# A change to a kernel

A Trainium2 kernel in raw Bass. Each change is traced through the code before it is run; then its result is given, and at the end why.

## The inputs

From the reference program:

~~~python
D_MODEL = 1024
BATCH = 1
SEQ = 256
DEPTH = 2
N_MIXERS = 2
N_RET_LAYERS = (DEPTH + 1) // 2
N_MLA_LAYERS = DEPTH // 2
MIX_WIDTH = D_MODEL
MEM_LEN = 256
MEM_HEADS = 4
MEM_HEAD_DIM = 64
MEM_WIDTH = MEM_HEADS * MEM_HEAD_DIM
TOK_WIDTH = MIX_WIDTH - MEM_WIDTH
RET_HEADS = 6
RET_DK = 128
RET_DV = TOK_WIDTH // RET_HEADS
RET_CHUNK = 128
RET_IN = 4 * TOK_WIDTH + MEM_WIDTH
MLA_HEADS = 6
MLA_NOPE = 64
MLA_ROPE = 32
MLA_DV = TOK_WIDTH // MLA_HEADS
MLA_Q_RANK = 256
MLA_KV_RANK = 128
MLA_IN = MLA_Q_RANK + MLA_KV_RANK + MLA_ROPE + MEM_WIDTH
MLA_SCALE = (MLA_NOPE + MLA_ROPE) ** -0.5
Q_BLOCK = 128
D_FF = 2816
FFN_RES_WEIGHT = 0.5
ROPE_THETA = 10000.0
NORM_EPS = 1e-6
MIX_WIDTH_2 = D_MODEL
ATTN_HEADS = 8
ATTN_HEAD_DIM = 64
ATTN_DIM = ATTN_HEADS * ATTN_HEAD_DIM
CONV_DIM = D_MODEL // 4
CONV_WIDTH = 3
POOL_WINDOWS = (2, 4, 8, 16)
N_POOL_GROUPS = len(POOL_WINDOWS)
POOL_DIM = D_MODEL // 4
POOL_GD = POOL_DIM // N_POOL_GROUPS
RMS_EPS = 1e-6
def setup_inputs(seed=0):
    out = dict(first_inputs(seed))
    for name, value in second_inputs(seed + 1).items():
        if name != "x":
            out[name + "_2"] = value
    return out
def setup_inputs(seed=0):
    import zlib
    import numpy as np
    out = dict(_drawn_inputs(seed))
    spreads = {}
    factors = {'mem_norm': 6.028,
     'ret_head_norm': 7.554,
     'mla_q_norm': 4.536,
     'mla_kv_norm': 3.075,
     'pool_scale_2': 3.431}
    for name, (base, spread) in spreads.items():
        noise = np.random.default_rng([zlib.crc32(name.encode()), seed]).standard_normal(out[name].shape)
        drawn = base * np.exp(spread * noise) if base else spread * noise
        out[name] = __import__('jax').numpy.asarray(drawn.astype(out[name].dtype))
    for name, factor in factors.items():
        out[name] = (out[name] * factor).astype(out[name].dtype)
    return out
~~~

## The kernel

This version passes the check below. Parts that the changes do not touch are left out, as marked.

~~~python
import math
from contextlib import ExitStack
import numpy as np
import concourse.bass as bass
from concourse import mybir
P = 128
S = 256
T = S // P
D = 1024
KD = D // P
FF = 2816
SLOT = 2048
# ... lines 13 to 27 left out
CONST = {}
_at = 0
for _name, _width in (("ident", P), ("ones", P), ("tri", P),
                      ("negmask", CAUSAL), ("addmask", CAUSAL), ("poolrc", 2 * S),
                      ("invret", 1), ("sign", 1), ("invmla", 16),
# ... lines 33 to 44 left out
BIG = 11264
WARM = (3, 2, 6)
def constants():
# ... lines 48 to 67 left out
    put("sign", np.where(np.arange(P) < 64, -1.0, 1.0))
    put("invmla", np.tile(inv(ROPE), (P, 1)))
    return c
def build(nc, ins, out):
# ... lines 72 to 74 left out
    with ctx:
        sb = lambda name, shape, dt=f32: ctx.enter_context(nc.sbuf_tensor(name, shape, dt))
        ps = lambda name, n: ctx.enter_context(nc.psum_tensor(name, [P, n], f32))
        sem = lambda name: ctx.enter_context(nc.semaphore(name))
# ... lines 79 to 102 left out
        trig = sb("trig", [P, 2, S + 2 * 16])
        lgd = sb("lgd", [P, 2 * HEADS_R])
        big = sb("big", [P, BIG])
        cst = lambda name: const[:, CONST[name][0]:CONST[name][1]]
        ident = cst("ident")
        class Area:
            def __init__(self):
                self.at = 0
            def take(self, *shape):
                n = int(np.prod(shape))
                v = big[:, self.at:self.at + n]
                self.at += n
                assert self.at <= BIG
                if len(shape) == 2:
                    v = v.rearrange("p (a b) -> p a b", a=shape[0])
                if len(shape) == 3:
                    v = v.rearrange("p (a b c) -> p a b c", a=shape[0], b=shape[1])
                return v
        ar = Area()
        decay = ar.take(HEADS_R, 2 * S)
        r_q, r_k = ar.take(HEADS_R, S), ar.take(HEADS_R, S)
        r_v, r_g = ar.take(T, TOK), ar.take(T, TOK)
        r_sc = ar.take(2, 2 * S)
        ar_soft = ar.at
        qm_T = ar.take(2, S)
        prob = r_sc
# ... lines 129 to 136 stand in the diff
        am = Area()
        q_nat = am.take(T, HEADS_M * QKW)
        kv_nat = am.take(T, HEADS_M * (NOPE + DV))
        k_nat = am.take(T, HEADS_M * QKW)
        mq_T, mk2_T = am.take(HEADS_M, S), am.take(HEADS_M, S)
        c_nat = am.take(T, QR + KVR)
        kr = am.take(T, ROPE)
        rt = am.take(4, HEADS_M * 16)
        assert am.at <= ar_soft
        prob_T = upd[:, :].rearrange("p (a b) -> p a b", a=2)
        as_ = Area()
        s_q, s_k = as_.take(4, S), as_.take(4, S)
        s_v = as_.take(T, AH * AD)
        gate_b, gate_c, conv_h, pool_p = (as_.take(2, S) for _ in range(4))
        z_abs = as_.take(2, CAUSAL)
        z_ln = as_.take(2, CAUSAL)
        z_lk = as_.take(2, CAUSAL)
        z_a = as_.take(2, CAUSAL)
        conv_u, conv_y = as_.take(2, S), as_.take(2, S)
        pool_a, pool_b, pool_c, pool_e = (as_.take(2, S) for _ in range(4))
# ... lines 157 to 180 left out
        early = (mid[0:2], mid[2:4], [bank6, bank7])
        late = tuple([b[:, :] for b in pair] for pair in ((bank0, bank1), (bank6, bank7), (bank6, bank7)))
        raw_in = [sem(f"raw_in{r}") for r in range(RING)]
        hi_ready, lo_ready = sem("hi_ready"), sem("lo_ready")
        slot_done, first_half = sem("slot_done"), sem("first_half")
        silu_half, prod_half = sem("silu_half"), sem("prod_half")
        silu_done, prod_done = sem("silu_done"), sem("prod_done")
        act_hi_done, act_lo_done, act_turned = sem("act_hi_done"), sem("act_lo_done"), sem("act_turned")
        down_done = sem("down_done")
        square, update = sem("square"), sem("update")
        post_ss, post_rs, x_new = sem("post_ss"), sem("post_rs"), sem("x_new")
        post_sq = sem("post_sq")
        diag_ready, row_mm, row_ready = sem("diag_ready"), sem("row_mm"), sem("row_ready")
        gate_side_out, gate_summed, up_side_out, up_out = (sem(n) for n in ("gate_side_out", "gate_summed", "up_side_out", "up_out"))
        gate_out, gate_scaled, trig_scaled = sem("gate_out"), sem("gate_scaled"), sem("trig_scaled")
        pre_ss, pre_rs, pre_xn = sem("pre_ss"), sem("pre_rs"), sem("pre_xn")
        turned, h_hi_done, h_lo_done = sem("turned"), sem("h_hi_done"), sem("h_lo_done")
        const_in, x_in, small_in = sem("const_in"), sem("x_in"), sem("small_in")
        ident_in, mem_in = sem("ident_in"), [sem("mem_in0"), sem("mem_in1")]
        w0_half_in, w0_half_hi, w0_half_lo, half_set = sem("w0_half_in"), sem("w0_half_hi"), sem("w0_half_lo"), sem("half_set")
# ... lines 201 to 207 stand in the diff
        g_scaled = sem("g_scaled")
        r_scores, r_decayed, r_out, r_copied = sem("r_scores"), sem("r_decayed"), sem("r_out"), sem("r_copied")
        r_var, r_rs_ready, r_mix = sem("r_var"), sem("r_rs_ready"), sem("r_mix")
        m_turned, m_hi_done, m_lo_done = sem("m_turned"), sem("m_hi_done"), sem("m_lo_done")
        a_scores, a_max, a_exp, a_norm = sem("a_scores"), sem("a_max"), sem("a_exp"), sem("a_norm")
        a_turned, a_probT, a_out, a_hi, a_lo = (sem(n) for n in ("a_turned", "a_probT", "a_out", "a_hi", "a_lo"))
        c_ss, c_rs, c_xn = sem("c_ss"), sem("c_rs"), sem("c_xn")
        c_turned, c_hi_done, c_lo_done = sem("c_turned"), sem("c_hi_done"), sem("c_lo_done")
        uq_mm, uq_out, ukv_mm, ukv_out = sem("uq_mm"), sem("uq_out"), sem("ukv_mm"), sem("ukv_out")
        qk_ready, qk_turned, qk_T = sem("qk_ready"), sem("qk_turned"), sem("qk_T")
        s_z, s_abs, s_ln, s_lk = sem("s_z"), sem("s_abs"), sem("s_ln"), sem("s_lk")
        s_cs, s_min, s_exp, s_out, s_hi, s_lo = (sem(n) for n in ("s_cs", "s_min", "s_exp", "s_out", "s_hi", "s_lo"))
        conv_done, conv_hi, conv_lo = sem("conv_done"), sem("conv_hi"), sem("conv_lo")
        pool_d, pool_mm, pool_hi, pool_lo = sem("pool_d"), sem("pool_mm"), sem("pool_hi"), sem("pool_lo")
        pool_w_zero = sem("pool_w_zero")
        warm_set = sem("warm_set")
        mem_gain_in, mem_gain_mm = sem("mem_gain_in"), sem("mem_gain_mm")
        low_begun, low_mid = sem("low_begun"), sem("low_mid")
        block = ctx.enter_context(nc.Block())
        first_slot, n = [], N_MEM
# ... lines 228 to 367 left out
        def _(pe):
            mm, tr = nc.tensor.matmul, nc.tensor.transpose
            def take(n, at=None):
                pe.wait_ge(lo_ready, (n if at is None else at) + 1)
# ... lines 372 to 397 left out
            def gemm_rows_into(n, o, t, k_tiles, width, c0, n_cols, hi, lo):
                r = n % RING
                for i, k in enumerate(k_tiles):
                    c = i * width + c0
                    ts = slice(t * P, (t + 1) * P)
                    first, end = i == 0, i == len(k_tiles) - 1
                    mm(o, hi[:, k, ts], w_hi[:, r, c:c + n_cols], start=first, stop=False)
# ... lines 405 to 447 left out
            def first_slots(p, n, banks, hi=h_hi, lo=h_lo, second=lambda: None):
# ... lines 449 to 476 left out
                second()
# ... lines 478 to 480 left out
            def spread_scale(u):
                pe.wait_ge(diag_ready, ROWS_BEFORE[u] + 1)
                for t in range(T):
                    last = mm(row_bank[:, t * P:(t + 1) * P], cst("ones"), row_diag[:, t, :], start=True, stop=True)
                last.then_inc(row_mm, 1)
            def down_of(n, k0, t, hi, lo, first, end, halves=range(2)):
                r, ts = n % RING, slice(t * P, (t + 1) * P)
                for j in range(2):
                    for part, (a, w) in enumerate(((hi, w_hi), (hi, w_lo), (lo, w_hi))):
                        for c in halves:
                            last = mm(down[t][:, c * 512:(c + 1) * 512], a[:, k0 + j, ts],
                                      w[:, r, j * D + c * 512:j * D + (c + 1) * 512],
                                      start=(first and j == 0 and part == 0), stop=(end and j == 1 and part == 2))
                return last
            def gemm_down(n, k0, first, at=None, second=lambda: None):
                take(n, at)
                for t in range(T):
                    if t == T - 1:
                        second()
                    last = down_of(n, k0, t, m_hi, m_lo, first, False)
# ... lines 501 to 555 left out
                if 0 <= i - 3 < len(heads):
                    head_out(heads[i - 3], banks)
            def pair_scores(heads):
                for a, _, _, _, _ in heads:
                    wait(pe, a_exp, 2 * (a - 1))
                for t in range(T):
                    for a, q, k, _, _ in heads:
                        last = mm(early[0][a % 2][:, t * S:(t + 1) * S], q[:, t * P:(t + 1) * P], k, start=True, stop=True)
                        if t == T - 1:
                            last.then_inc(a_scores, 1)
            def pair_out_mem(heads):
                for a, _, _, _, _ in heads:
                    pe.wait_ge(a_probT, a + 1)
                    wait(pe, a_lo, a - 1)
                for kt in range(2):
                    for a, _, _, value, (o0, o1) in heads:
                        last = mm(early[2][a % 2][o0:o1, 0:S], value(kt), prob_T[:, a % 2, kt * S:(kt + 1) * S], start=(kt == 0), stop=(kt == 1))
                        if kt == 1:
                            last.then_inc(a_out, 1)
            def mem_step(heads, i):
                first, second = heads[0:2], heads[2:4]
# ... lines 577 to 586 stand in the diff
                        prob_turn(head)
                if i == 6:
                    pair_out_mem(second)
            def ret_step(h):
                if h < HEADS_R:
                    pe.wait_ge(roped, 3 + h // 2 + 1)
                    wait(pe, r_decayed, h - 1)
                    for s in range(2):
                        last = mm(mid[h % 2][:, s * S:(s + 1) * S], r_k[:, h, s * P:(s + 1) * P], r_q[:, h, :], start=True, stop=True)
                    last.then_inc(r_scores, 1)
                if h:
                    g = h - 1
                    pe.wait_ge(r_decayed, g + 1)
                    wait(pe, r_copied, g - 1)
                    for t in range(T):
                        for s in range(2):
                            last = mm(mid[2 + g % 2][:, t * P:(t + 1) * P], r_sc[:, g % 2, s * S + t * P:s * S + (t + 1) * P],
                                      r_v[:, s, g * DV:(g + 1) * DV], start=(s == 0), stop=(s == 1))
                    last.then_inc(r_out, 1)
            def turn_pair(p):
                pe.wait_ge(r_mix, p + 1)
# ... lines 608 to 651 left out
            for u, kind in enumerate(SUBLAYERS):
                b = first_slot[u]
                if kind == "ffn":
                    e, g0, g1 = CHUNKS * ffns, (CHUNKS - 1) * ffns, (CHUNKS - 2) * ffns
                    first_slots(u + 1, b, gemm_bank, second=lambda: pe.wait_ge(evac, evacs[0]))
# ... lines 657 to 776 left out
                else:
# ... lines 778 to 787 left out
                    def pair_sums(s):
# ... lines 789 to 791 left out
                        tri, ones = cst("tri"), cst("ones")
# ... lines 793 to 843 left out
                def second():
# ... lines 845 to 860 left out
                else:
                    gemm_down(b, 2 * WO_ORDER[kind][0], True, second=second)
# ... lines 863 to 874 left out
                gemm_down(b + 1, 2 * WO_ORDER[kind][1], False, second=second_of_next)
# ... lines 876 to 880 left out
        def _(sc):
            act_fn = nc.scalar.activation
            link = linker(sc, act_link)
            def square_sum(src, dst, s, scale, bias):
                junk_free()
                act_fn(junk[:, 0:src.shape[1]], src, ACT.Square, scale=scale, accum_out=dst).then_inc(square, 1)
                squares[0] += 1
                junk_free()
                act_fn(dst, dst, ACT.Copy, bias=bias).then_inc(s, 1)
            def both_halves(parts, dst, s):
                junk_free()
                act_fn(dst, parts[1], ACT.Identity, bias=parts[0]).then_inc(s, 1)
# ... lines 893 to 895 left out
            def high(n, at=None, base=None, width=SLOT):
# ... lines 897 to 905 left out
                act_fn(w_hi[:, r, 0:width], raw[:, r, 0:width], ACT.Copy).then_inc(hi_ready, 1)
# ... lines 907 to 916 left out
            def row_copy():
                rows[0] += 1
                sc.wait_ge(row_mm, rows[0])
                act_fn(row_scale[:, :], row_bank, ACT.Copy).then_inc(row_ready, 1)
            rows = [0]
            def pre_high_half(p, t, c):
                dst = m_hi if p == 0 else h_hi
                sc.wait_ge(turned, 4 * p + 2 * t + c + 1)
                act_fn(dst[:, 4 * c:4 * c + 4, t * P:(t + 1) * P],
# ... lines 926 to 929 left out
            def first_high(c):
                sc.wait_ge((w0_half_in, raw_in[0])[c], 16)
                h = slice(c * SLOT // 2, (c + 1) * SLOT // 2)
                act_fn(w_hi[:, 0, h], raw[:, 0, h], ACT.Copy).then_inc((w0_half_hi, hi_ready)[c], 1)
            def post_half(u, t, c):
# ... lines 935 to 941 left out
                act_fn(junk[:, c * 512:(c + 1) * 512], down[t][:, c * 512:(c + 1) * 512], ACT.Square, scale=D ** -0.5 / half,
                       accum_out=parts[c]).then_inc(post_sq, 1)
                sc.wait_ge(post_sq, 4 * u + 2 * t + c + 1)
                if c == 0:
                    act_fn(parts[0], parts[0], ACT.Copy, bias=EPS / half ** 2).then_inc(square, 1)
# ... lines 947 to 968 left out
            def copy_out(n, dst, func=ACT.Copy, scale=1.0, width=SC):
                sc.wait_ge(slot_done, n + 1)
                src = gemm_bank[evacs[0] % 2][:, :].rearrange("p (a b) -> p a b", a=2)[:, :, 0:width]
                act_fn(dst, src, func, scale=scale).then_inc(evac, 1)
                evacs[0] += 1
            def first_out(t, n, p, dsts):
# ... lines 975 to 978 left out
                for dst, s, c0, c1 in dsts:
                    at = side_of(n, s) * SC
                    last = act_fn(dst, bank[:, at + c0:at + c1], ACT.Copy, scale=scale_of(t) if p else 1.0)
                last.then_inc(evac, 1)
                evacs[0] += 1
            def rows_out(n, u, dsts, func=ACT.Copy):
# ... lines 985 to 987 left out
                for dst, c0, c1 in dsts:
                    for t in range(T):
                        last = act_fn(dst[:, t, :], src[:, t, c0:c1], func, scale=scale_of(t))
                last.then_inc(evac, 1)
                evacs[0] += 1
            def head_high(head, banks=early):
                a, _, parts, k = head
                sc.wait_ge(a_out, a + 1)
                act_fn(m_hi[parts, k, :], banks[2][a % 2][parts, 0:S], ACT.Copy).then_inc(a_hi, 1)
            def head_exp(head, banks=early):
                a, scale, _, _ = head
                sc.wait_ge(a_max, a + 1)
                wait(sc, a_turned, a - 1)
                for t in range(T):
                    act_fn(prob[:, a % 2, t * S:(t + 1) * S], banks[0][a % 2][:, t * S:(t + 1) * S], ACT.Exp, bias=sm[:, a % 2, t, 1:2],
                           scale=scale_of(t) if scale is None else scale, accum_out=sm[:, a % 2, t, 2:3]).then_inc(a_exp, 1)
            def prob_copy(head, banks=early):
                a = head[0]
                sc.wait_ge(a_turned, a + 1)
                wait(sc, a_out, a - 1)
                act_fn(prob_T[:, a % 2, :], banks[1][a % 2], ACT.Copy).then_inc(a_probT, 1)
            def soft_step(heads, i, banks=early, slot=None):
                if 0 <= i - 4 < len(heads):
                    head_high(heads[i - 4], banks)
                if slot is not None:
                    high(slot)
                if banks is late and 0 <= i - 2 < len(heads):
                    prob_copy(heads[i - 2], banks)
                if i < len(heads):
                    head_exp(heads[i], banks)
                if banks is early and 0 <= i - 2 < len(heads):
                    prob_copy(heads[i - 2], banks)
            def mem_heads(a0):
# ... lines 1021 to 1028 stand in the diff
            for t in range(T):
                pre_sum(0, t)
            for c in range(2):
                pre_high_half(0, 0, c)
                first_high(c)
            high(1)
            pre_high(0, 1)
            high(2)
            for n in range(N_MEM):
                if n == 3:
                    pre_high(1, 0)
                if n < 2:
                    first_out(n, 0, 0, [(mv[:, s, n, :], s, 0, SC) for s in range(2)])
                else:
                    copy_out(n, mk_T[:, n % 2, :, :])
                high(n + 3)
                if n == 0:
                    for t in range(T):
                        pre_sum(1, t)
            pre_high(1, 1)
# ... lines 1049 to 1055 stand in the diff
                if kind == "ffn":
                    e, g0, g1 = CHUNKS * ffns, (CHUNKS - 1) * ffns, (CHUNKS - 2) * ffns
                    def side(parts, dst, s, n):
                        sc.wait_ge(slot_done, n)
                        act_fn(dst, parts[:, :, 1, :], ACT.Copy).then_inc(s, 1)
                    def silu(i):
                        sc.wait_ge(gate_out, g0 + i)
                        act_fn(silu_g, silu_g, ACT.Silu).then_inc(silu_done, 1)
                    def act_high(i, k0=0):
                        sc.wait_ge(prod_done, e + 1 + i)
                        act_fn(m_hi[:, k0:k0 + 2, :], act.rearrange("p (a b) -> p a b", a=2), ACT.Copy).then_inc(act_hi_done, 1)
                    wait(sc, prod_done, e)
                    at = side_of(b, 0) * SC
                    for t in range(T):
                        sc.wait_ge(*((first_half, u + 2) if t == 0 else (slot_done, b + 2)))
                        sc.wait_ge(pre_rs, 2 * (u + 1) + t + 1)
                        act_fn(silu_g[:, t * S:(t + 1) * S], gemm_bank[t][:, at:at + SC], ACT.Silu, scale=scale_of(t)).then_inc((silu_half, silu_done)[t], 1)
                    high(b + 3)
                    row_copy()
                    high(b + 4)
                    side(gate_parts, gate_side, gate_side_out, b + 3)
                    sc.wait_ge(act_turned, ffns + 1)
                    act_fn(m_hi[:, 2:4, :], turn_bank.rearrange("p (a b) -> p a b", a=2), ACT.Copy).then_inc(act_hi_done, 1)
                    silu(1)
                    high(b + 5)
                    side(up_parts, up_side, up_side_out, b + 4)
                    high(b + 6)
                    act_high(1)
                    high(b + 7)
                    with sc.Fori(1, CHUNKS - TAIL) as i:
                        side(gate_parts, gate_side, gate_side_out, b + 3 + 3 * i)
                        high(b + 5, b + 5 + 3 * i, (i, b + 5))
                        silu(i + 1)
                        high(b + 6, b + 6 + 3 * i, (i, b + 6))
                        side(up_parts, up_side, up_side_out, b + 5 + 3 * i)
                        act_high(i + 1)
                        high(b + 7, b + 7 + 3 * i, (i, b + 7))
                    n = b + 2 + 3 * (CHUNKS - TAIL)
# ... lines 1094 to 1101 stand in the diff
                            high(n + 4)
                        n += 2
                    b += N_FFN
                    ffns += 1
                else:
                    if kind == "ret":
                        mem = mem_heads(0)
                        def pair_high(p):
                            sc.wait_ge(m_turned, p + 1)
                            act_fn(m_hi[:, 2 * p:2 * p + 2, :], (bank6, bank7)[p % 2][:, :].rearrange("p (k t) -> p k t", k=2),
                                   ACT.Copy).then_inc(m_hi_done, 1)
                        def steps(at):
                            if at in SOFT_AT:
                                mem_step(mem, SOFT_AT[at])
                            if RET_AT.get(at, 0):
                                g = RET_AT[at] - 1
                                sc.wait_ge(r_out, g + 1)
                                act_fn(nat[:, :, g * DV:(g + 1) * DV], mid[2 + g % 2][:, 0:2 * P].rearrange("p (t d) -> p t d", t=2),
                                       ACT.Copy).then_inc(r_copied, 1)
                            if at in TURN_AT:
                                pair_high(TURN_AT[at])
                        for j in range(N_RET):
                            steps((j, 0))
                            if 4 <= j < 10:
                                sc.wait_ge(slot_done, b + j + 1)
                                wait(sc, roped, j - 4)
                                bank = gemm_bank[evacs[0] % 2]
                                act_fn(rope_sw[0:64, :], bank[64:P, :], ACT.Copy).then_inc(rope_swapped, 1)
                                act_fn(rope_sw[64:P, :], bank[0:64, :], ACT.Copy).then_inc(evac, 1)
                                evacs[0] += 1
                            elif j < 2:
# ... lines 1133 to 1138 stand in the diff
                                copy_out(b + j, qm_T, scale=MD ** -0.5)
                            else:
                                rows_out(b + j, u, [(r_g[:, :, (j - 10) * SC:(j - 9) * SC], 0, SC)], ACT.Silu)
                            if 1 <= j <= 3:
                                sc.wait_ge(expo_ready, HEADS_R)
                                for h in (2 * j - 2, 2 * j - 1):
                                    act_fn(decay[:, h, :], decay[:, h, :], ACT.Exp).then_inc(decay_ready, 1)
                            steps((j, 1))
                            high(b + j + 3)
                        b += N_RET
                    elif kind == "mla":
                        def squares_of(t):
                            sc.wait_ge(evac, evacs[0])
                            square_sum(c_nat[:, t, 0:QR], stat[:, 16 + 2 * t:17 + 2 * t], c_ss, QR ** -0.5, EPS)
                            square_sum(c_nat[:, t, QR:QR + KVR], stat[:, 17 + 2 * t:18 + 2 * t], c_ss, KVR ** -0.5, EPS)
                        first_out(0, b, u + 1, [(c_nat[:, 0, 0:QR], 0, 0, QR), (c_nat[:, 0, QR:QR + KVR], 1, 0, KVR), (kr[:, 0, :], 1, KVR, KVR + ROPE)])
                        squares_of(0)
                        first_out(1, b, u + 1, [(c_nat[:, 1, 0:QR], 0, 0, QR), (c_nat[:, 1, QR:QR + KVR], 1, 0, KVR), (kr[:, 1, :], 1, KVR, KVR + ROPE)])
                        squares_of(1)
                        high(b + 3, width=2 * HEADS_M * QKW)
                        high(b + 4, width=HEADS_M * (NOPE + DV))
                        copy_out(b + 2, qm_T, scale=MD ** -0.5)
                        sc.wait_ge(c_turned, 1)
                        act_fn(c_hi[:, 0:2, :], bank6[:, :].rearrange("p (a b) -> p a b", a=2), ACT.Copy).then_inc(c_hi_done, 1)
                        sc.wait_ge(c_turned, 2)
                        act_fn(c_hi[:, 2, :], bank7[:, 0:S], ACT.Copy).then_inc(c_hi_done, 1)
# ... lines 1165 to 1170 left out
                        for t in range(T):
                            for c in range(2):
                                act_fn(q_nat[:, t, c * half:(c + 1) * half], uq_banks[2 * t + c][:, 0:half], ACT.Copy).then_inc(uq_out, 1)
                        high(b + 5)
                        third = HEADS_M * (NOPE + DV) // 3
                        def kv_out(i):
# ... lines 1177 to 1181 left out
                            act_fn(kv_nat[:, t, c * third:(c + 1) * third], gemm_bank[i % 2][:, 0:third], ACT.Copy).then_inc(ukv_out, 1)
                        def qk_copy(i):
                            sc.wait_ge(qk_turned, i + 1)
                            dst = (mq_T if i < 3 else mk2_T)[0:QKW, 2 * (i % 3):2 * (i % 3) + 2, :]
                            act_fn(dst, qk_banks[i][0:QKW, :].rearrange("p (a b) -> p a b", a=2), ACT.Copy).then_inc(qk_T, 1)
# ... lines 1187 to 1201 left out
                    else:
# ... lines 1203 to 1211 left out
                        def pair_exp(s):
                            sc.wait_ge(s_min, c0 + s + 1)
                            wait(sc, s_out, c0 + s)
                            act_fn(z_a, z_abs, ACT.Exp).then_inc(s_exp, 1)
                        def pair_high(s):
                            sc.wait_ge(s_out, c0 + s + 1)
                            act_fn(m_hi[:, s, :], (bank6, bank7)[s % 2][:, 0:S], ACT.Copy).then_inc(s_hi, 1)
                        def pair_log(s):
# ... lines 1220 to 1223 left out
                            act_fn(z_abs, z, ACT.Abs).then_inc(s_abs, 1)
                            sc.wait_ge(s_abs, 3 * (c0 + s) + 1)
                            act_fn(z_abs, z_abs, ACT.Exp, scale=-1.0).then_inc(s_abs, 1)
                            sc.wait_ge(s_abs, 3 * (c0 + s) + 2)
                            wait(sc, s_lk, c0 + s)
                            act_fn(z_ln, z_abs, ACT.Ln, bias=1.0).then_inc(s_abs, 1)
# ... lines 1230 to 1248 left out
                        for j in range(2):
                            act_fn(m_hi[:, 6 + j, :], bank0[:, j * S:(j + 1) * S], ACT.Copy, scale=small[:, j, 3:4]).then_inc(pool_hi, 1)
                        sc.wait_ge(conv_done, 2 * (sticks + 1))
                        act_fn(m_hi[:, 4:6, :], conv_y, ACT.Copy).then_inc(conv_hi, 1)
# ... lines 1253 to 1261 left out
        def _(ve):
# ... lines 1263 to 1344 left out
            def head_low(head, banks=early):
# ... lines 1346 to 1349 left out
            def head_max(head, banks=early):
                a, scale, _, _ = head
                ve.wait_ge(a_scores, a + 1)
                link(v.reduce_max(sm[:, a % 2, :, 0], banks[0][a % 2].rearrange("p (a b) -> p a b", a=2), AX.X))
                if scale is None:
                    for t in range(T):
                        last = v.tensor_scalar(sm[:, a % 2, t, 1:2], sm[:, a % 2, t, 0:1], stat[:, 4 + t:5 + t], -1.0, ALU.mult, ALU.mult)
                else:
                    last = v.tensor_scalar(sm[:, a % 2, :, 1], sm[:, a % 2, :, 0], -scale, None, ALU.mult)
                last.then_inc(a_max, 1)
            def head_norm(head):
                a = head[0]
                ve.wait_ge(a_exp, 2 * a + 2)
                link(v.reciprocal(sm[:, a % 2, :, 3], sm[:, a % 2, :, 2]))
                for t in range(T):
                    row = prob[:, a % 2, t * S:(t + 1) * S]
                    last = v.tensor_scalar(row, row, sm[:, a % 2, t, 3:4], None, ALU.mult)
                last.then_inc(a_norm, 1)
            def soft_step(heads, i, banks=early):
                if 0 <= i - 4 < len(heads):
                    head_low(heads[i - 4], banks)
                if i < len(heads):
                    head_max(heads[i], banks)
                if 0 <= i - 1 < len(heads):
                    head_norm(heads[i - 1])
            def mem_heads(a0):
# ... lines 1376 to 1383 stand in the diff
            def positions():
                ve.wait_ge(small_in, SMALL_FIRST)
                ve.wait_ge(const_in, 16)
                link(v.tensor_copy(posf[:, 0:S], pos_row[:, :]))
                link(v.tensor_copy(posf[:, S:S + T], pos_col[:, :]))
            def products():
                a0 = ang[:, 0, :]
                link(v.tensor_scalar(a0[:, 0:S], posf[:, 0:S], cst("invret"), None, ALU.mult))
                for t in range(T):
                    link(v.tensor_scalar(a0[:, S + 16 * t:S + 16 * t + 16], cst("invmla"), posf[:, S + t:S + t + 1], None, ALU.mult))
            def angles():
                a0, a1, a2, a3 = (ang[:, j, :] for j in range(4))
                magic = 1.5 * 2.0 ** 23
                link(v.tensor_scalar(a1, a0, 1.0 / (2.0 * math.pi), magic, ALU.mult, ALU.add))
                link(v.tensor_scalar(a1, a1, magic, None, ALU.subtract))
                turn1 = 6.28125
                turn2 = round((2.0 * math.pi - turn1) * 2.0 ** 21) / 2.0 ** 21
                turn3 = 2.0 * math.pi - turn1 - turn2
                link(v.scalar_tensor_tensor(a2, a1, -turn1, a0, ALU.mult, ALU.add))
                link(v.scalar_tensor_tensor(a0, a1, -turn2, a2, ALU.mult, ALU.add))
                link(v.scalar_tensor_tensor(a2, a1, -turn3, a0, ALU.mult, ALU.add))
            def angles_end():
                a0, a1, a2, a3 = (ang[:, j, :] for j in range(4))
                pi = float(np.nextafter(np.float32(math.pi), np.float32(0)))
                link(v.tensor_scalar(a2, a2, -pi, pi, ALU.max, ALU.min))
                link(v.tensor_scalar(a1, a2, -1.0, None, ALU.mult))
                link(v.tensor_tensor(a1, a1, a2, ALU.max))
                v.tensor_scalar(a3, a1, -1.0, math.pi / 2, ALU.mult, ALU.add).then_inc(ang_ready, 1)
# ... lines 1412 to 1433 left out
            for u, kind in enumerate(SUBLAYERS):
                b = first_slot[u]
                if kind == "ffn":
# ... lines 1437 to 1476 left out
                    low(b + 3)
                    low(b + 4)
                    ve.wait_ge(act_hi_done, e + 1)
                    v.tensor_tensor(m_lo[:, 2:4, :], turn_bank.rearrange("p (a b) -> p a b", a=2),
                                    m_hi[:, 2:4, :].bitcast(f32), ALU.subtract).then_inc(act_lo_done, 1)
                    gate(1)
                    low(b + 5)
                    gate_scale(1)
                    product(1)
                    low(b + 6)
                    act_low(1)
                    low(b + 7)
                    if u == 0:
                        angles()
                    with ve.Fori(1, CHUNKS - TAIL) as i:
                        gate(i + 1)
                        low(b + 5, b + 5 + 3 * i)
                        gate_scale(i + 1)
                        low(b + 6, b + 6 + 3 * i)
                        product(i + 1)
# ... lines 1497 to 1504 stand in the diff
                        gate_scale(CHUNKS - TAIL + i)
                        last_product(CHUNKS - TAIL + i, n + 2)
                        act_low(CHUNKS - TAIL + i, 2 * i)
                        if i < TAIL - 1:
                            low(n + 4)
                        n += 2
                    b += N_FFN
                    ffns += 1
                else:
                    if kind == "ret":
                        mem = mem_heads(0)
                        def statistics(h):
                            ve.wait_ge(r_copied, h + 1)
                            for t in range(T):
                                last = v.bn_stats(bn[:, 2 * h + t, :], nat[:, t, h * DV:(h + 1) * DV])
                            link(last)
                            for t in range(T):
                                last = v.bn_aggr(mean_var[:, 2 * h + t, :], bn[:, 2 * h + t, :])
                            link(last)
                            if h % 2:
# ... lines 1525 to 1538 left out
                            ve.wait_ge(m_hi_done, p + 1)
                            v.tensor_tensor(m_lo[:, 2 * p:2 * p + 2, :], (bank6, bank7)[p % 2][:, :].rearrange("p (k t) -> p k t", k=2),
                                            m_hi[:, 2 * p:2 * p + 2, :].bitcast(f32), ALU.subtract).then_inc(m_lo_done, 1)
                        def steps(at):
                            if at in SOFT_AT:
                                mem_step(mem, SOFT_AT[at])
                            h = RET_AT.get(at)
                            if h is not None and h < HEADS_R:
                                ve.wait_ge(r_scores, h + 1)
                                ve.wait_ge(decay_ready, h + 1)
                                wait(ve, r_out, h - 1)
                                v.scalar_tensor_tensor(r_sc[:, h % 2, :], mid[h % 2], P ** -0.5, decay[:, h, :],
                                                       ALU.mult, ALU.mult).then_inc(r_decayed, 1)
                            if h is not None and h >= 2:
                                statistics(h - 2)
                            if h == HEADS_R - 1:
                                gate_pair(0)
                            if at == (12, 0):
                                statistics(HEADS_R - 1)
                                gate_pair(1)
                                pair_low(0)
# ... lines 1560 to 1567 stand in the diff
                            if j < 4:
                                continue
                            steps((j, 0))
                            low(b + j + 2)
                            if 4 <= j < 10:
                                ve.wait_ge(slot_done, b + j + 1)
                                ve.wait_ge(trig_scaled, 1)
                                wait(ve, roped, j - 4)
                                ve.wait_ge(rope_swapped, j - 3)
                                ve.wait_ge(evac, N_MEM + j + 1)
                                v.tensor_tensor(rope_t[:, :].rearrange("p (a b) -> p a b", a=2),
                                                gemm_bank[j % 2][:, :].rearrange("p (a b) -> p a b", a=2),
                                                trig[:, 0:1, 0:S].broadcast_to([P, 2, S]), ALU.mult).then_inc(rope_cos, 1)
                            steps((j, 1))
                        pair_low(1)
                        low(b + 15)
                        gate_pair(2)
                        b += N_RET
                    elif kind == "mla":
                        def rotate(x1, x2, t, heads):
                            n = heads * 16
                            tmp = [rt[:, j, 0:n].rearrange("p (a b) -> p a b", a=heads) for j in range(4)]
                            at = S + 16 * t
                            c = trig[:, 0:1, at:at + 16].broadcast_to([P, heads, 16])
                            s = trig[:, 1:2, at:at + 16].broadcast_to([P, heads, 16])
# ... lines 1593 to 1648 left out
                    else:
# ... lines 1650 to 1667 left out
                        def pair_min(s):
                            ve.wait_ge(s_cs, c0 + s + 1)
                            cs = down[s % 2][:, :].rearrange("p (a b) -> p a b", a=2)
                            for g in range(2):
                                last = v.scalar_tensor_tensor(z_abs[:, g, :], cs[:, g, 0:CAUSAL], 0.0, cst("addmask"), ALU.min, ALU.add)
# ... lines 1673 to 1676 left out
                        def pair_keep(s):
# ... lines 1678 to 1682 left out
                            for g in range(2):
                                last = v.tensor_tensor(z_lk[:, g, :], z_ln[:, g, :], cst("negmask"), ALU.mult)
# ... lines 1685 to 1734 left out
        def _(gp):
            g = nc.gpsimd
            link = linker(gp, pool_link)
            half = minus_half
            def pre_root(p, t):
                gp.wait_ge(pre_ss, 2 * p + t + 1)
                g.tensor_tensor(stat[:, 4 + t:5 + t], stat[:, t:t + 1], half[:, 0:1], ALU.pow).then_inc(pre_rs, 1)
            def post_root(u, t):
                gp.wait_ge(post_ss, 2 * u + t + 1)
                g.tensor_tensor(stat[:, 12 + t:13 + t], stat[:, 8 + t:9 + t], half[:, 0:1], ALU.pow).then_inc(post_rs, 1)
            def load_gain(buf, s, src):
                gp.dma_start(buf[:, :], src.partition_broadcast(P)).then_inc(s, 16)
            def low_first_half(u):
                n = first_slot[u + 1] + 1
                gp.wait_ge(hi_ready, n + 1)
                gp.wait_ge(slot_done, n - RING + 1)
# ... lines 1751 to 1755 left out
            def load_pre_gain(p):
                wait(gp, pre_xn, 4 * p)
                load_gain(pre_gain, pre_in, gain_row(p - 1, 0))
            def load_post_gain(u):
                wait(gp, x_new, 4 * u)
                load_gain(post_gain, post_in, gain_row(u, 1))
            g.memset(half[:, :], -0.5).then_inc(half_set, 1)
            gp.wait_ge(half_set, 1)
            for t in range(T):
                pre_root(0, t)
            gp.wait_ge(w0_half_hi, 1)
            h = slice(0, SLOT // 2)
            g.tensor_tensor(w_lo[:, 0, h], raw[:, 0, h], w_hi[:, 0, h].bitcast(f32), ALU.subtract).then_inc(w0_half_lo, 1)
            load_gain(pre_gain, pre_in, gain_row(0, 0))
            for t in range(T):
                pre_root(1, t)
            gp.wait_ge(const_in, 16)
            gp.wait_ge(small_in, SMALL_FIRST)
            for h in range(HEADS_R):
                e = decay[:, h, :]
                g.tensor_scalar(e, offsets[:, 0, :], lgd[:, h:h + 1], None, ALU.mult)
                link(g.tensor_scalar(rope_t[:, :], offsets[:, 1, :], lgd[:, HEADS_R + h:HEADS_R + h + 1], None, ALU.mult))
                last = g.tensor_tensor(e, e, rope_t[:, :], ALU.add)
                last.then_inc(expo_ready, 1)
                gp.wait_ge(expo_ready, h + 1)
            g.memset(pool_w[:, :, :], 0.0).then_inc(pool_w_zero, 1)
# ... lines 1782 to 1789 stand in the diff
                    for j in range(6):
                        gp.wait_ge(rope_swapped, j + 1)
                        gp.wait_ge(evac, N_MEM + 4 + j + 1)
                        gp.wait_ge(trig_scaled, 1)
                        link(g.tensor_tensor(rope_sw[:, :].rearrange("p (a b) -> p a b", a=2), rope_sw[:, :].rearrange("p (a b) -> p a b", a=2),
                                             trig[:, 1:2, 0:S].broadcast_to([P, 2, S]), ALU.mult))
                        gp.wait_ge(rope_cos, j + 1)
                        dst = (r_q if j < 3 else r_k)[:, 2 * (j % 3):2 * (j % 3) + 2, :]
                        g.tensor_tensor(dst, rope_t[:, :].rearrange("p (a b) -> p a b", a=2),
                                        rope_sw[:, :].rearrange("p (a b) -> p a b", a=2), ALU.add).then_inc(roped, 1)
                    for p in range(3):
                        gp.wait_ge(evac, N_MEM + 11 + p)
                        c = slice(p * SC, (p + 1) * SC)
                        for t in range(T):
                            last = g.tensor_tensor(r_g[:, t, c], r_g[:, t, c], hgain[:, c], ALU.mult)
                        last.then_inc(g_scaled, 1)
                        gp.wait_ge(r_var, p + 1)
                        r = r_rs[:, 4 * p:4 * p + 4]
                        g.tensor_tensor(r, r, half[:, 0:4], ALU.pow).then_inc(r_rs_ready, 1)
                elif kind == "mla":
                    for t in range(T):
                        gp.wait_ge(c_ss, 2 * t + 2)
                        g.tensor_tensor(stat[:, 24 + 2 * t:26 + 2 * t], stat[:, 16 + 2 * t:18 + 2 * t], half[:, 0:2], ALU.pow).then_inc(c_rs, 1)
                elif kind == "stick":
                    gp.wait_ge(evac, 4 + N_RET + 3 + 10 * sticks + 5)
                    wait(gp, pool_mm, sticks)
# ... lines 1816 to 1822 left out
                    link(g.tensor_tensor(pool_c, pool_c, cst("poolrc").rearrange("p (a b) -> p a b", a=2), ALU.mult))
# ... lines 1824 to 1850 left out
~~~

## The check

Each version is built for the chip and then run in the instruction-level simulator with its race detector on. The run must end, and the outputs must be finite and agree with the reference within bounds. A version can fail by a data race, a semaphore race, a deadlock, NaN or inf, wrong values, a read of memory that it has not written, or a refusal by the build. The simulator fills memory that was never written with NaN and refuses most reads of bytes that still belong to an earlier tile.

## Change 1, to the kernel above

~~~diff
--- before.py
+++ after.py
@@ -129,8 +129,8 @@
         af = Area()
         af.take(HEADS_R, 2 * S)
         silu_g, act = af.take(2 * S), af.take(2 * S)
+        ang = big[:, af.at:af.at + 4 * (S + 2 * 16)].rearrange("p (a b) -> p a b", a=4)
         mem_rows = af.take(T, D)
-        ang = af.take(4, S + 2 * 16)
         posf = af.take(S + T)
         offsets = af.take(2, 2 * S)
         gate_side, up_side = af.take(2, S), af.take(2, S)
@@ -201,7 +201,7 @@
         pre_in, post_in = sem("pre_in"), sem("post_in")
         out_done = sem("out_done")
         dve_link, pool_link, act_link = sem("dve_link"), sem("pool_link"), sem("act_link")
-        ang_ready, trig_ready, table_ready = sem("ang_ready"), sem("trig_ready"), sem("table_ready")
+        ang_ready, trig_ready = sem("ang_ready"), sem("trig_ready")
         expo_ready, decay_ready = sem("expo_ready"), sem("decay_ready")
         evac = sem("evac")
         rope_swapped, rope_cos, roped = sem("rope_swapped"), sem("rope_cos"), sem("roped")
@@ -577,10 +577,11 @@
                 if i == 0:
                     pair_scores(first)
                 if i == 2:
+                    pair_scores(second)
+                if i == 3:
                     for head in first:
                         prob_turn(head)
-                    pair_scores(second)
-                if i == 3:
+                if i == 4:
                     pair_out_mem(first)
                 if i == 5:
                     for head in second:
@@ -1021,8 +1022,8 @@
                 return [(a0 + h, None, slice(64 * (h % 2), 64 * (h % 2) + 64), 6 + h // 2) for h in range(MH)]
             def mem_step(heads, i):
                 first, second = heads[0:2], heads[2:4]
-                todo = {0: ((head_exp, first),), 2: ((prob_copy, first), (head_exp, second)), 4: ((head_high, first),),
-                        5: ((prob_copy, second),), 7: ((head_high, second),)}
+                todo = {0: ((head_exp, first),), 3: ((prob_copy, first), (head_exp, second)),
+                        5: ((head_high, first), (prob_copy, second)), 7: ((head_high, second),)}
                 for step, pair in todo.get(i, ()):
                     for head in pair:
                         step(head)
@@ -1049,7 +1050,8 @@
             def tables():
                 sc.wait_ge(ang_ready, 1)
                 act_fn(trig[:, 0, :], ang[:, 3, :], ACT.Sin).then_inc(trig_ready, 1)
-                act_fn(trig[:, 1, :], ang[:, 2, :], ACT.Sin).then_inc(trig_ready, 1)
+                act_fn(trig[:, 1, 0:S], ang[:, 2, 0:S], ACT.Sin, scale=cst("sign")).then_inc(trig_ready, 1)
+                act_fn(trig[:, 1, S:S + 32], ang[:, 2, S:S + 32], ACT.Sin).then_inc(trig_ready, 1)
             ffns, sticks = 0, 0
             for u, kind in enumerate(SUBLAYERS):
                 b = first_slot[u]
@@ -1094,8 +1096,6 @@
                     for i in range(1, TAIL):
                         side(gate_parts, gate_side, gate_side_out, n + 1)
                         high(n + 3)
-                        if u == 0 and i == 1:
-                            tables()
                         silu(CHUNKS - TAIL + i)
                         act_high(CHUNKS - TAIL + i, 2 * i)
                         if i < TAIL - 1:
@@ -1133,6 +1133,7 @@
                                 first_out(j, b, u + 1, [(r_v[:, j, s * SC:(s + 1) * SC], s, 0, SC) for s in range(2)])
                                 if j == 1:
                                     row_copy()
+                                    tables()
                             elif j < 3:
                                 rows_out(b + j, u, [(r_v[:, :, j * SC:(j + 1) * SC], 0, SC)])
                             elif j == 3:
@@ -1376,8 +1377,8 @@
                 return [(a0 + h, None, slice(64 * (h % 2), 64 * (h % 2) + 64), 6 + h // 2) for h in range(MH)]
             def mem_step(heads, i):
                 first, second = heads[0:2], heads[2:4]
-                todo = {0: ((head_max, first),), 1: ((head_norm, first),), 2: ((head_max, second),), 3: ((head_norm, second),),
-                        4: ((head_low, first),), 7: ((head_low, second),)}
+                todo = {0: ((head_max, first),), 1: ((head_norm, first),), 2: ((head_max, second),), 4: ((head_norm, second),),
+                        5: ((head_low, first),), 7: ((head_low, second),)}
                 for step, pair in todo.get(i, ()):
                     for head in pair:
                         step(head)
@@ -1497,8 +1498,6 @@
                         act_low(i + 1)
                         low(b + 7, b + 7 + 3 * i)
                     n = b + 2 + 3 * (CHUNKS - TAIL)
-                    if u == 0:
-                        angles_end()
                     for i in range(1, TAIL):
                         gate(CHUNKS - TAIL + i)
                         low(n + 3)
@@ -1560,8 +1559,10 @@
                         for j in range(N_RET):
                             if j < 3:
                                 low(b + j + 3)
-                            if j == 1:
-                                ve.wait_ge(table_ready, 1)
+                            if j == 0:
+                                angles_end()
+                            if j == 3:
+                                ve.wait_ge(trig_ready, 3)
                                 ve.wait_ge(row_ready, ROWS_BEFORE[u] + 1)
                                 v.tensor_tensor(trig[:, :, 0:S], trig[:, :, 0:S], row_scale[:, :].unsqueeze(1).broadcast_to([P, 2, S]),
                                                 ALU.mult).then_inc(trig_scaled, 1)
@@ -1782,8 +1783,6 @@
             gp.wait_ge(pre_xn, 4)
             load_post_gain(0)
             load_pre_gain(2)
-            gp.wait_ge(trig_ready, 2)
-            g.tensor_scalar(trig[:, 1, 0:S], trig[:, 1, 0:S], cst("sign"), None, ALU.mult).then_inc(table_ready, 1)
             sticks = 0
             for u, kind in enumerate(SUBLAYERS):
                 if kind == "ret":
~~~

### Trace

1. Hunks in diff order.
 - `ang` becomes a raw slice of `big` at `af.at`, over `mem_rows`; `posf`, `offsets`, `gate_side`, `up_side` move down by 1152 floats.
 - `table_ready` is dropped.
 - PE `mem_step`: second scores stay at 2, first turn goes to 3, first output to 4.
 - ACT `mem_step`: copy first and exp second at 3; high first and copy second at 5.
 - `tables`: the sine is split in two, with `scale=cst("sign")`; `trig_ready` now gets three increments.
 - ACT calls `tables()` at ret j == 1 instead of in the u == 0 tail.
 - DVE `mem_step`: norm second at 4, low first at 5.
 - DVE `angles_end()` moves to ret j == 0, and the trig scaling to j == 3.
 - GpSimd loses its `trig_ready` wait and its sign multiply.

2. Addresses in floats. `af`: decay 0–3072, silu_g 3072–3584, act 3584–4096, mem_rows 4096–6144. `ang` is 4·288 = 1152, at 4096–5248 (was 6144–7296). posf is 6144–6402, offsets 6402–7426, gate_side 7426–7938, up_side 7938–8450. `ar`: r_q 3072–4608, r_k 4608–6144, r_v 6144–7680, r_g 7680–9216, r_sc 9216–10240. So `ang` now lies on r_q heads 4 and 5 and on r_k heads 0 to 2, and no longer on r_v.

3. Must `ang` have left r_v? ACT writes r_v in `first_out(0, ...)` at j = 0 and `first_out(1, ...)` at j = 1, and `tables()` follows both. The new place avoids this. r_q and r_k are written by GpSimd after `gp.wait_ge(trig_scaled, 1)`; that increment comes from the DVE after `ve.wait_ge(trig_ready, 3)`, which follows ACT's reads of `ang`. Closed.

4. Does anything in the u = 0 ffn overwrite `ang` between `angles()` and `angles_end()`? The ffn writes silu_g and act (below 4096) and gate_side and up_side (from 7426). None meets 4096–5248, so the angles survive to ret.

5. `products()` writes a0 = 4096–4384, which is mem_rows row 0, columns 0 to 287. Has the memory norm read it by then? The call site and the DVE norm are in left-out lines. ACT's `pre_sum(0, t)` leads to pre_ss, then `pre_root`, then pre_rs. If the DVE normalises the memory rows, as the pre_xn counts suggest, a `products()` after that norm is ordered behind ACT's read. The printed lines neither show nor contradict this. This stays a residual risk.

6. offsets now lies under r_v[:, 0, 0:512] (6144–6656) and r_v[:, 1, 0:512] (6912–7424). GpSimd reads offsets in the exponent loop, and ACT's `sc.wait_ge(expo_ready, HEADS_R)` comes only at j = 1 after `first_out(1, ...)`. Is the j = 0 write unordered? GpSimd runs `gp.wait_ge(expo_ready, h + 1)` in each trip, so it leaves the loop only after the sixth addition, and its offsets reads, have completed. Then it issues `load_post_gain(0)`. The gain is for u = 0's residual update, whose x_new feeds the norm of ret's input; `post_root` and `pre_root` are defined on GpSimd too. ACT's write waits for ret's slots, computed from that x_new. The consuming lines are left out, but the gain and the roots have no other purpose. Closed on that chain.

7. gate_side and up_side lie over r_v, r_g, z_a and conv_u, among others. Their last ffn reads come before the products that feed the down projection, and so before x_new and the next sublayer's writes. In the other direction, ACT writes gate_side after slots whose input came from the earlier sublayer's output. Same-core tables do not cross offsets: 7426 is its exact end.

8. Removing GpSimd's part also removes the DVE's wait on it. What did that wait order? rope_t: GpSimd writes and reads it in the exponent loop, and the DVE writes it at j = 4. Now ACT waits `expo_ready` 6 at j = 1 and then issues `high(b + 4)`; the DVE's `low(b + 4)` depends on that high part. At j = 4 the DVE also waits `rope_swapped` 1 from ACT. The WAR stays ordered. GpSimd reaches the ret branch earlier, but first waits `rope_swapped`, `evac` and `trig_scaled`.

9. Deadlock at the tables? ACT j = 0 ends with `high(b + 3)`. DVE j = 0 runs `low(b + 3)`, then `angles_end()`, raising ang_ready. ACT j = 1 runs row_copy, then `tables()` waits ang_ready 1, then `high(b + 4)`. DVE j = 1 and 2 do low(b+4) and low(b+5), from ACT's j = 1 and j = 2. DVE j = 3 waits trig_ready 3 and row_ready, both given by ACT at j = 1. At j = 4 `trig_scaled` is already issued. No circle.

10. Is the new ACT operand legal and loaded? The Trainium skill on ScalarE says an ACTIVATE takes scale as a [128,1] per-partition pointer. "sign" has width 1. The DVE waited const_in in `positions()` before the chain ending in ang_ready, so the constant has landed. The function is sin(±a), with |a| ≤ π after the clamp, which equals ±sin(a). Slices 0:256 and 256:288 cover the row's 288 columns. All three increments come from ACT, so the wait for 3 needs all of them. The MLA columns get no sign, as before.

11. The mem steps, heads 0,1 then 2,3.
 - PE 2: `wait(pe, a_exp, 2 * (a - 1))` asks 2 and 4, from ACT 0. It overwrites mid[0:2] after the first exps.
 - DVE 2: maxima wait a_scores 3 and 4, from PE 2. Overwriting sm is safe, since DVE 1 waited a_exp 2 and 4.
 - PE 3: turns the first heads, after DVE 1's norms.
 - ACT 3: copies wait a_turned 1 and 2; exps of heads 2,3 wait the same counts, so prob is free.
 - PE 4: waits a_probT 1 and 2, from ACT 3.
 - DVE 4: waits a_exp 6 and 8, from ACT 3.
 - ACT 5: head_high waits a_out 1 and 2 (PE 4); prob_copy waits a_turned 3 and 4 (PE 5), and its a_out 1 and 2 free prob_T.
 - DVE 5: head_low is the natural follower of ACT 5's a_hi.
 - PE 6: waits a_probT 3 and 4 (ACT 5) and a_lo 1 and 2 (DVE 5).
 Every wait points to the same or an earlier step; same-step arrows are PE to DVE to ACT at 0, PE to DVE at 2, PE to ACT at 3, PE to ACT to DVE at 5, ACT to DVE at 7. No cycle. The body of prob_turn is left out; its natural partners are a_norm and a_probT.

12. Does the shift reach ret's use of mid and r_sc? The last PE uses of the second pair remain at 5 and 6, and PE 6's a_probT wait covers exp and copy of heads 2,3. SOFT_AT and RET_AT are left out, but these closing steps did not move.

13. row_scale is read at j = 3 instead of 1; the next row_copy belongs to a later sublayer, after x_new. The scaled trig is read first at j = 4. Closed.

14. Weighing. No fault appears in the printed lines. The riskiest new accesses are `ang` over mem_rows, whose norm order is unseen, and r_v over offsets at j = 0, closed by `gp.wait_ge(expo_ready, h + 1)` ahead of `load_post_gain(0)`. `ang` against r_q and r_k is closed by `ve.wait_ge(trig_ready, 3)`. The forecast is a pass; a race on mem_rows would be the likeliest miss.

Verdict before the run: it passes the check (chance of passing: 80 in 100).

### Result

The version passed the check. It also gave the right result on a Trainium2 chip.

## Why change 1 passed

A near version failed with a data race:

~~~text
RaceCondition: Single-core race (core 0)
READ(big) without proper synchronization with prior op WRITE(big) which is Activation instruction #126, but this READ is only synchronized with Activation instructions through #125.
Prior Instruction I-7231 : ACT Activation wait:S[pre_rs]>=6 out=[dt.float32@big_set+6912:[[11264, 128], [1, 256]]] in=[dt.float32@up_banks_set+512:[[1024, 128], [1, 256]], 0, dt.float32@stat_set+5:[[32, 128], [1, 1]], 0] func=ActivationFunctionType.Copy 
[cut]
~~~

From that version to this one:

~~~diff
--- before.py
+++ after.py
@@ -130,6 +130,6 @@
         af.take(HEADS_R, 2 * S)
         silu_g, act = af.take(2 * S), af.take(2 * S)
+        ang = big[:, af.at:af.at + 4 * (S + 2 * 16)].rearrange("p (a b) -> p a b", a=4)
         mem_rows = af.take(T, D)
-        ang = af.take(4, S + 2 * 16)
         posf = af.take(S + T)
         offsets = af.take(2, 2 * S)
~~~

The easiest place to break was the storage of `ang`, because `angles_end()` and `tables()` now run inside the ret sublayer while ACT is already filling `r_v`. By the code, `r_v` is floats 6144–7680 of `big`. After `mem_rows`, `ang` would be 6144–7296; the line `ang = big[:, af.at:af.at + 4 * (S + 2 * 16)]` ahead of `mem_rows` puts it at 4096–5248.

The near version lacks only that placement. Its message names an ACT write at `big_set+6912`, 256 wide, waiting `pre_rs` 6: this is `first_out(1, ...)` storing `r_v[:, 1, 0:256]`. With the old placement `a2` is 6720–7008 and `a3` 7008–7296, so the write covers parts of both. The reader is cut; likely it is `angles_end()` reading `a2` on the DVE, which nothing orders with that ACT write.

At the new place the later owners are `r_q` and `r_k`. GpSimd writes them after `gp.wait_ge(trig_scaled, 1)`, which the DVE raises only after `ve.wait_ge(trig_ready, 3)`, that is, after all three sine reads. The rule, from the code and the message, is that each reuse of bytes in `big` must be ordered after the last access to them.

The trace in hindsight. The forecast was right. Step 3 decided it: it asked whether `ang` had to leave `r_v` and closed the new overlap with `r_q` and `r_k`; step 9 showed that the moved calls form no circle. Step 5 left open whether the memory norm has read `mem_rows` before `products()` writes 4096–4384; the pass settles that for the simulator, and the chip gave the right result in its run. Step 6 rested on left-out lines that consume the gain, step 7 named `z_a` and `conv_u` although `CAUSAL` is not printed, and step 11 took the body of `prob_turn` as given.

To carry over. When work on a scratch view is moved into a later phase of a kernel whose views share one buffer, compute its float range against every view that phase writes, and find the wait that orders each overlap.
